# A change to a kernel

A Trainium2 kernel in Tile for eight cores. Each change is traced through the code before it is run; then its result is given, and at the end why.

## The inputs

From the reference program:

~~~python
D_MODEL = 1024
BATCH = 1
SEQ = 128
DEPTH = 2
DEC_BATCH = 1
DEC_SEQ = 128
PAST_LEN = 128
GRID_W = 64
N_MIXERS = 2
N_ATTN_LAYERS = (DEPTH + N_MIXERS - 1) // N_MIXERS
N_CONV_LAYERS = DEPTH // N_MIXERS
N_HEADS = 8
HEAD_DIM = 64
V_DIM = 2 * HEAD_DIM
ROPE_THETA = 10000.0
Q_BLOCK = 128
CONV_WIDTH = 31
N_EXPERTS = 16
N_GROUPS = 4
EXPERTS_PER_GROUP = N_EXPERTS // N_GROUPS
TOP_K = 2
D_EXPERT = 512
EPS = 1e-6
kernel_name = 'hybrid_diffattn_conformer_moe_prefix_dit_step'
~~~

The reference program's inputs, by name, type and shape, before any split over the cores:

~~~text
x_prompt: bfloat16 [1, 128, 1024]
x_sample: bfloat16 [1, 128, 1024]
cache_k: bfloat16 [1, 1, 128, 8, 128]
cache_v: bfloat16 [1, 1, 128, 8, 128]
c: bfloat16 [1, 1024]
c_ctx: bfloat16 [1024]
norm1_g: bfloat16 [2, 1024]
norm2_g: bfloat16 [2, 1024]
ada_w: bfloat16 [2, 1024, 6144]
ada_b: bfloat16 [2, 6144]
attn_w_qkv: bfloat16 [1, 1024, 3072]
attn_w_o: bfloat16 [1, 1024, 1024]
attn_lambda_q1: bfloat16 [1, 64]
attn_lambda_k1: bfloat16 [1, 64]
attn_lambda_q2: bfloat16 [1, 64]
attn_lambda_k2: bfloat16 [1, 64]
attn_subln_g: bfloat16 [1, 128]
conv_w_pw1: bfloat16 [1, 1024, 2048]
conv_b_pw1: bfloat16 [1, 2048]
conv_w_dw: bfloat16 [1, 31, 1024]
conv_b_dw: bfloat16 [1, 1024]
conv_ln_g: bfloat16 [1, 1024]
conv_ln_b: bfloat16 [1, 1024]
conv_w_pw2: bfloat16 [1, 1024, 1024]
conv_b_pw2: bfloat16 [1, 1024]
router_w: bfloat16 [1024, 16]
router_bias: bfloat16 [16]
moe_w_gate: bfloat16 [2, 16, 1024, 512]
moe_w_up: bfloat16 [2, 16, 1024, 512]
moe_w_down: bfloat16 [2, 16, 512, 1024]
final_norm_g: bfloat16 [1024]
~~~

## The kernel

This version passes the check below. Parts that the changes do not touch are left out, as marked.

~~~python
import math
import numpy as np
import concourse.bass as bass
import ml_dtypes
from concourse import mybir
ALL = ("core_a", "core_b", "hbm")
RG = [list(range(8))]
BF = mybir.dt.bfloat16
F32 = mybir.dt.float32
ACT = mybir.ActivationFunctionType
ALU = mybir.AluOpType
AX = mybir.AxisListType
EPS = 1e-6
def input_shard_spec():
    return {
        "x_prompt": (None, ALL, None),
        "x_sample": (None, ALL, None),
        "cache_k": (None, None, None, ALL, None),
        "cache_v": (None, None, None, ALL, None),
        "ada_w": (None, None, ALL),
        "ada_b": (None, ALL),
        "conv_w_dw": (None, None, ALL),
# ... lines 23 to 27 left out
def _rope_consts():
# ... lines 29 to 33 left out
    C = np.zeros((128, 128), np.float32)
    S = np.zeros((128, 128), np.float32)
    R = np.zeros((128, 128), np.float32)
# ... lines 37 to 39 left out
        S[d] = sin[:, ax, f]
# ... lines 41 to 45 left out
def _bcast(ap, shape):
    return ap.broadcast_to(shape)
def kernel(tc, ins, outs):
# ... lines 49 to 56 left out
    thr_np = np.broadcast_to(np.tile(thr.reshape(1, 16), (1, 4)), (32, 64)).copy()
# ... lines 58 to 69 left out
    with es:
        W = es.enter_context(tc.sbuf_pool(name="W", bufs=1))
        P = es.enter_context(tc.sbuf_pool(name="P", bufs=1))
        PS = es.enter_context(tc.psum_pool(name="PS", bufs=2))
        def ps_misc(shape, dt, name):
            return PS.tile(shape, dt, name=name, tag="misc", bufs=2)
        def ps_gu(shape, dt, name):
            return PS.tile(shape, dt, name=name, tag="gu", bufs=3)
        ps_w = PS.tile([128, 512], F32, name="ps_w", tag="warm", bufs=1)
        def warm(n, after, w, cols=512):
            with tc.issue_after(after.ins):
                for _ in range(n):
                    nc.tensor.matmul(ps_w[:, 0:cols], lhsT=w[:, 0:128], rhs=w[:, 0:cols], start=True, stop=True)
        def ps_y(shape, dt, name):
            return PS.tile(shape, dt, name=name, tag="y", bufs=2)
        SYNC = mybir.DependencyInfo(mybir.DependencyClass.Sync, mybir.DependencyReason.DATA)
        NOSYNC = mybir.DependencyInfo(mybir.DependencyClass.NoSync, mybir.DependencyReason.DATA)
        bulk_q = []
        gates = []
        def gate(inst):
            gates.append(inst)
        def bulk(dst, src, depth=3):
            d = nc.sync.dma_start(out=dst, in_=src)
            if not bulk_q:
                for f in (first[0], first[2]):
                    tc.add_manual_dep(d.ins, f.ins.name, NOSYNC, reason="order")
            if bulk_q:
                tc.add_manual_dep(d.ins, bulk_q[-1].ins.name, NOSYNC, reason="order")
            if len(bulk_q) >= depth:
                tc.add_manual_dep(d.ins, bulk_q[-depth].ins.name, SYNC, reason="depth")
            while gates:
                tc.add_manual_dep(d.ins, gates.pop().ins.name, SYNC, reason="gate")
            bulk_q.append(d)
        x_nat = P.tile([32, 1024], BF, name="x_nat", tag="nat")
        cond_r = P.tile([16, 128], BF, name="cond_r")
        cb = P.tile([128, 160], BF, name="cb")
# ... lines 106 to 112 left out
        ident = cb[:, 0:128]
        tabl = P.tile([1, 2], F32, name="tabl")
        nc.vector.memset(tabl[:], 0.0)
        cf = P.tile([128, 512], F32, name="cf")
# ... lines 117 to 119 left out
        VA = P.tile([45, 128], BF, name="VA")
        VB = P.tile([66, 128], BF, name="VB")
        vrow = {}
        off = [0, 45]
        def vload(t, name, src, n, eng=nc.sync):
            V = (VA, VB)[t]
            base = (0, 45)[t]
            eng.dma_start(out=V[off[t] - base : off[t] - base + n, :], in_=src)
            vrow[name] = off[t]
            off[t] += n
        nc.scalar.activation(out=tabl[:], in_=tabl[:], func=ACT.Tanh)
        ada = [W.tile([128, 8, 768], BF, name=f"ada{l}", tag=f"ada{l}") for l in range(2)]
# ... lines 132 to 139 left out
        wqkv = W.tile([128, 8, 3, 128], BF, name="wqkv", tag="wqkv")
        qkvv = ins["attn_w_qkv"][0].rearrange("(k p) (c n) -> p k c n", p=128, c=3)
        def load_qkv(c):
            for h in range(2):
                bulk(wqkv[:, 4 * h : 4 * h + 4, c, :], qkvv[:, 4 * h : 4 * h + 4, c, bass.ds(pid * 128, 128)])
        load_qkv(0)
        load_qkv(1)
        ck = P.tile([128, 128], BF, name="ck")
        cv = P.tile([128, 128], BF, name="cv")
        lamr = P.tile([1, 256], BF, name="lamr")
        def load_sq(w, src, ks=range(8)):
            v = src.rearrange("(k p) n -> p k n", p=128)
            for k in ks:
                bulk(w[:, k, :], v[:, k, :])
        wg, wu, wd = {}, {}, {}
        def load_gu(l, e):
            tg = "A" if (l, e) in ((0, 0), (1, 1)) else f"{l}{e}"
            wg[l, e] = W.tile([128, 8, 512], BF, name=f"wg{l}{e}", tag="wg" + tg)
            wu[l, e] = W.tile([128, 8, 512], BF, name=f"wu{l}{e}", tag="wu" + tg)
            gv = ins["moe_w_gate"][l, e].rearrange("(k p) n -> p k n", p=128)
            uv = ins["moe_w_up"][l, e].rearrange("(k p) n -> p k n", p=128)
            for w, v in ((wg[l, e], gv), (wu[l, e], uv)):
                for k in range(0, 8, 2):
                    bulk(w[:, k : k + 2, :], v[:, k : k + 2, :])
        def load_d(l, e):
            tg = "A" if (l, e) in ((0, 0), (1, 1)) else f"{l}{e}"
            wd[l, e] = W.tile([128, 4, 1024], BF, name=f"wd{l}{e}", tag="wd" + tg)
            dv = ins["moe_w_down"][l, e].rearrange("(k p) n -> p k n", p=128)
            for k in range(4):
                bulk(wd[l, e][:, k, :], dv[:, k, :])
        ones_d = P.tile([128, 128], BF, name="ones_d")
        nc.vector.memset(ones_d[:], 1.0 / 1024.0)
        ones_f = P.tile([1, 128], F32, name="ones_f")
        nc.vector.memset(ones_f[:], 1.0)
        mhalf = P.tile([128, 2], F32, name="mhalf")
        nc.vector.memset(mhalf[:], -0.5)
        ones32 = P.tile([32, 128], BF, name="ones32")
        nc.vector.memset(ones32[:], 0.5)
        ysbB = [P.tile([128, 1024], BF, name=f"ysbB{l}") for l in range(2)]
        for l in range(2):
            nc.gpsimd.memset(ysbB[l][:], 0.0)
        upad = P.tile([128, 2, 158], BF, name="upad")
        nc.vector.memset(upad[:], 0.0)
        def allgather(dst, src, pattern, stream):
            with tc.collective(replica_groups=RG, shared_outs=[dst], sems=1, stream=stream) as cc:
                (recv,) = cc.sems
                inc = cc.remote_dma_broadcast_einops(dst, src, remote_sem=recv, repeat=pattern)
                cc.wait_inc(recv, inc, acquire=[dst])
        def alltoall(dst, src, pattern, stream):
            with tc.collective(replica_groups=RG, shared_outs=[dst], sems=1, stream=stream) as cc:
                (recv,) = cc.sems
                inc = cc.remote_dma_broadcast_einops(dst, src, remote_sem=recv, rearrange=pattern)
                cc.wait_inc(recv, inc, acquire=[dst])
        def load_small():
            nc.sync.dma_start(out=ck[:], in_=ins["cache_k"][0, 0, :, 0, :])
            nc.sync.dma_start(out=cv[:], in_=ins["cache_v"][0, 0, :, 0, :])
            for i, n in enumerate(["attn_lambda_q1", "attn_lambda_q2", "attn_lambda_k1", "attn_lambda_k2"]):
                nc.sync.dma_start(out=lamr[:, 64 * i : 64 * i + 64], in_=ins[n][:, :])
        ps_c = ps_misc([128, 16], BF, "ps_c")
        nc.tensor.transpose(ps_c[:], cond_r[:], ident[0:16, 0:16])
        condf = P.tile([128, 8, 2], F32, name="condf")
        cth = P.tile([128, 8, 2], F32, name="cth")
# ... lines 202 to 204 left out
        condT = P.tile([128, 8, 2, 2], BF, name="condT")
# ... lines 206 to 208 left out
        def modulation(l):
            ps = ps_misc([128, 6, 2, 2], F32, f"ps_mod{l}")
            for k in range(8):
                for j in range(6):
                    mod_mm = nc.tensor.matmul(
                        ps[:, j].rearrange("p c s -> p (c s)"), lhsT=ada[l][:, k, 128 * j : 128 * j + 128],
                        rhs=condT[:, k].rearrange("p c s -> p (c s)"), start=(k == 0 and j == 0), stop=(k == 7 and j == 5),
                    )
            own = P.tile([128, 6, 2], F32, name=f"mod_own{l}")
            b = VT[:, vrow["ada_b"] + 6 * l : vrow["ada_b"] + 6 * l + 6]
            nc.vector.scalar_tensor_tensor(
                out=own[:], in0=ps[:, :, 0, :], scalar=0.5, in1=b.unsqueeze(2).broadcast_to([128, 6, 2]),
                op0=ALU.mult, op1=ALU.add,
            )
            own_i = nc.vector.scalar_tensor_tensor(
                out=own[:], in0=ps[:, :, 1, :], scalar=0.5, in1=own[:], op0=ALU.mult, op1=ALU.add
            )
            if l == 0:
                warm(16, mod_mm, ada[0][:, 7, :])
                gate(own_i)
                load_qkv(2)
                load_small()
            return own
        def share_mod(l, own):
            al = P.tile([128, 8, 6, 2], F32, name=f"mod_all{l}")
# ... lines 234 to 236 left out
            for n, (gname, c) in enumerate([("n1g", 1), ("n2g", 4)]):
                A = P.tile([128, 8, 2], F32, name=f"modA{l}_{n}")
                g = VT[:, vrow[gname] + 8 * l : vrow[gname] + 8 * l + 8]
                nc.vector.scalar_tensor_tensor(
                    out=A[:], in0=m[:, 8 * c : 8 * c + 8, :], scalar=1.0,
                    in1=g.unsqueeze(2).broadcast_to([128, 8, 2]), op0=ALU.add, op1=ALU.mult,
                )
                res.append(A)
            mods.append(dict(
                A1=res[0][:], B1=m[:, 0:8, :], G1=m[:, 16:24, :],
                A2=res[1][:], B2=m[:, 24:32, :], G2=m[:, 40:48, :],
            ))
        ps_x = ps_misc([128, 8, 32], BF, "ps_x")
        for k in range(8):
            nc.tensor.transpose(ps_x[:, k, :], x_nat[:, 128 * k : 128 * k + 128], ident[0:32, 0:32])
        xT = P.tile([128, 8, 32], F32, name="xT0", tag="x", bufs=2)
        nc.vector.tensor_copy(out=xT[:], in_=ps_x[:])
        eye128 = P.tile([128, 128], F32, name="eye128")
        nc.gpsimd.tensor_copy(out=eye128[:], in_=ident)
        VT = P.tile([128, 111], F32, name="VT")
        def transpose_V(t):
            V, lo, n = ((VA, 0, 45), (VB, 45, 66))[t]
            ps_v = ps_misc([128, n], BF, f"ps_v{t}")
            nc.tensor.transpose(ps_v[:], V[:], ident[0:n, 0:n])
            nc.vector.tensor_copy(out=VT[:, lo : lo + n], in_=ps_v[:])
        eye_ms = P.tile([32, 32], F32, name="eye_ms")
        nc.vector.tensor_scalar(out=eye_ms[:], in0=ident[0:32, 0:32], scalar1=1.0 / 1024, scalar2=None, op0=ALU.mult)
        eye_f = P.tile([32, 32], F32, name="eye_f")
        nc.vector.tensor_copy(out=eye_f[:], in_=ident[0:32, 0:32])
        grams = []
        def rstd_tok(xt, tag):
            ps = ps_misc([32, 32], F32, "ps_ss" + tag)
            for k in range(8):
                gram = nc.tensor.matmul(ps[:], lhsT=xt[:, k, :], rhs=xt[:, k, :], start=(k == 0), stop=(k == 7))
            grams.append(gram)
            junk = P.tile([32, 32], F32, name="junk" + tag, tag="junk")
            ms = P.tile([32, 1], F32, name="ms" + tag, tag="ms")
            nc.vector.scalar_tensor_tensor(
                out=junk[:], in0=ps[:], scalar=1024.0 * EPS, in1=eye_ms[:], op0=ALU.add, op1=ALU.mult,
                accum_out=ms[:],
            )
            rs = P.tile([32, 1], F32, name="rs" + tag, tag="rs_tok")
            nc.gpsimd.tensor_tensor(out=rs[:], in0=ms[:], in1=mhalf[0:32, 0:1], op=ALU.pow)
            return rs
        rb_mm = []
        def rstd_T(xt, tag, rs=None):
            rs = rstd_tok(xt, tag) if rs is None else rs
            ps = ps_misc([128, 32], F32, "ps_rb" + tag)
            rb_mm.append(nc.tensor.matmul(ps[:], lhsT=rs[:].broadcast_to([32, 128]), rhs=eye_f[:], start=True, stop=True))
            return ps
        def b4(ap):
            return ap.unsqueeze(3).broadcast_to([128, 8, 2, 16])
        def v4(t):
            return t[:].rearrange("p k (s i) -> p k s i", s=2)
        def modulate_T(xt, A, B, tag, rs=None):
            ps = rstd_T(xt, tag, rs)
            t = P.tile([128, 8, 32], F32, name="ht" + tag, tag="ht")
            nc.vector.tensor_tensor(out=v4(t), in0=v4(xt), in1=b4(A), op=ALU.mult)
            t2 = P.tile([128, 8, 32], F32, name="xn" + tag, tag="xn")
            nc.vector.tensor_tensor(
                out=t2[:], in0=t[:], in1=ps[:].unsqueeze(1).broadcast_to([128, 8, 32]), op=ALU.mult
            )
            hb = P.tile([128, 8, 32], BF, name="hb" + tag, tag="hb", bufs=2)
            hb_i = nc.vector.tensor_tensor(out=v4(hb), in0=v4(t2), in1=b4(B), op=ALU.add)
            return t2, hb, hb_i
        ps_r0 = rstd_T(xT, "l0a")
        xr = P.tile([128, 8, 32], F32, name="xr", tag="xn")
# ... lines 304 to 308 left out
        M = mods[0]
        h1f = P.tile([128, 8, 32], F32, name="h1f", tag="ht")
        h1a = P.tile([128, 8, 32], F32, name="h1a", tag="rt")
        h1o = [P.tile([128, 8, 32], BF, name=f"h1o{p}") for p in range(2)]
        h1r = W.tile([128, 2, 8, 8, 32], BF, name="h1r", tag="wd10")
# ... lines 314 to 324 left out
        wo = W.tile([128, 8, 1024], BF, name="wo", tag="wo")
        load_sq(wo, ins["attn_w_o"][0])
        rw_b = P.tile([128, 8, 16], BF, name="rw_b")
        nc.sync.dma_start(out=rw_b[:], in_=ins["router_w"][:, :].rearrange("(k p) e -> p k e", p=128))
        rbias_b = P.tile([32, 16], BF, name="rbias_b")
# ... lines 330 to 345 left out
        with tc.issue_after(lo_i.ins):
            lprod = P.tile([1, 2, 64], F32, name="lprod")
# ... lines 348 to 350 left out
            lsum = P.tile([1, 2], F32, name="lsum")
            nc.vector.tensor_reduce(out=lsum[:], in_=lprod[:], axis=AX.X, op=ALU.add)
            lexp = P.tile([1, 2], F32, name="lexp")
            nc.scalar.activation(out=lexp[:], in_=lsum[:], func=ACT.Exp)
            nlam1 = P.tile([1, 1], F32, name="nlam1")
# ... lines 356 to 361 left out
            nlam = P.tile([128, 1], F32, name="nlam")
# ... lines 363 to 365 left out
            ckT = P.tile([128, 128], F32, name="ckT")
# ... lines 367 to 376 left out
        qk = P.tile([128, 2, 2, 128], F32, name="qk")
# ... lines 378 to 386 left out
        kv_nat = P.tile([128, 2, 128], BF, name="kv_nat")
        v_lat = P.tile([128, 128], BF, name="v_lat")
# ... lines 389 to 394 left out
        vt = P.tile([128, 2, 8, 16], BF, name="vt")
        nc.scalar.copy(out=vt[:], in_=ps_vt[:].rearrange("p r s i -> p s r i"))
# ... lines 397 to 399 left out
        nc.scalar.copy(out=kv_nat[:, 1, :], in_=ps_vn[:, 0, :])
        nc.scalar.copy(out=v_lat[:], in_=ps_vn[:, 1, :])
        rc = P.tile([128, 2, 128], F32, name="rc", tag="ht")
# ... lines 403 to 405 left out
        rs = P.tile([128, 2, 128], F32, name="rs", tag="rt")
# ... lines 407 to 409 left out
        qkr = P.tile([128, 2, 128], F32, name="qkr", tag="xn")
        nc.vector.tensor_tensor(out=qkr[:], in0=rc[:], in1=rs[:], op=ALU.add)
        def softmax(s, maps, n):
            mx = P.tile([128, 2], F32, name=f"mx{s}")
            nmx = P.tile([128, 2], F32, name=f"nmx{s}")
            sm = P.tile([128, 2], F32, name=f"sm{s}")
            rr = P.tile([128, 2], F32, name=f"rr{s}")
            ee = P.tile([128, 2, n, 128], BF, name=f"ee{s}")
# ... lines 418 to 426 left out
            aa = P.tile([128, n, 128], BF, name=f"aa{s}")
            a0 = P.tile([128, n, 128], F32, name=f"a0{s}")
# ... lines 429 to 438 left out
            aT = P.tile([128, n, 128], BF, name=f"aT{s}")
            nc.vector.tensor_copy(out=aT[:], in_=ps_a[:])
            return aT
        oT = P.tile([128, 8, 2, 16], BF, name="oT")
        def head_out(s, aT, vs):
# ... lines 444 to 446 left out
            osq = P.tile([128, 128], F32, name=f"osq{s}", tag="rt")
            orr = P.tile([128, 1], F32, name=f"orr{s}")
# ... lines 449 to 451 left out
            on = P.tile([128, 128], BF, name=f"on{s}")
# ... lines 453 to 472 left out
        with tc.issue_after(sq_i.ins):
            rw = P.tile([128, 8, 4, 2, 4], F32, name="rw")
            rbias = P.tile([32, 4, 2, 4], F32, name="rbias")
# ... lines 476 to 478 left out
        orec = P.tile([128, 8, 32], BF, name="orec")
# ... lines 480 to 483 left out
        def proj_T(w, act, tag):
            ps = ps_misc([128, 8, 32], F32, "ps_pr" + tag)
            for dt in range(8):
                for k in range(8):
                    nc.tensor.matmul(
                        ps[:, dt, :], lhsT=w[:, k, 128 * dt : 128 * dt + 128], rhs=act[:, k, :],
                        start=(k == 0), stop=(k == 7),
                    )
            return ps
        def residual(xt, ps_mix, G, tag):
            t = P.tile([128, 8, 32], F32, name="rt" + tag, tag="rt")
            nc.vector.tensor_tensor(out=v4(t), in0=ps_mix, in1=b4(G), op=ALU.mult)
            x2 = P.tile([128, 8, 32], F32, name="x" + tag, tag="x", bufs=2)
            nc.vector.tensor_tensor(out=x2[:], in0=xt[:], in1=t[:], op=ALU.add)
            return x2
        shift_r = {}
        def prep_router(l):
            bx = P.tile([128, 8, 32], F32, name=f"bx{l}", tag="rt")
            nc.vector.tensor_copy(out=v4(bx), in_=b4(mods[l]["B2"]))
            ps = ps_misc([32, 32], F32, f"ps_br{l}")
            for k in range(8):
                nc.tensor.matmul(
                    ps[:], lhsT=bx[:, k, :], rhs=rw[:, k].rearrange("p g d e -> p (g d e)"), start=(k == 0), stop=(k == 7)
                )
            shift_r[l] = P.tile([32, 32], F32, name=f"shift_r{l}")
            nc.vector.tensor_copy(out=shift_r[l][:], in_=ps[:])
# ... lines 510 to 513 left out
        xT = residual(xT, ps_mix[:].rearrange("p k (s i) -> p k s i", s=2), M["G1"], "l0b")
        def send_kv():
            ps_kn = ps_misc([128, 128], F32, "ps_kn")
            nc.tensor.transpose(ps_kn[:], qk[:, 1, 0, :], eye128[:])
            nc.scalar.copy(out=kv_nat[:, 0, :], in_=ps_kn[:])
            kvall = W.tile([128, 8, 256], BF, name="kvall", tag="wqkv")
            allgather(kvall[:], kv_nat[:].rearrange("p c n -> p (c n)"), "R p f -> S p R f", "kv")
            nc.sync.dma_start(out=outs[2][0, 0], in_=kvall[:, :, 0:128])
            nc.sync.dma_start(out=outs[3][0, 0], in_=kvall[:, :, 128:256])
        def moe(l, xT, M, during):
            T = f"m{l}"
            rs = rstd_tok(xT, T)
            t = P.tile([128, 8, 32], F32, name="ht" + T, tag="ht")
# ... lines 527 to 532 left out
            sc = P.tile([32, 4, 8], F32, name="sc" + T, tag="r_sc")
# ... lines 534 to 539 left out
            t2 = P.tile([128, 8, 32], F32, name="xn" + T, tag="xn")
# ... lines 541 to 543 left out
            hb = P.tile([128, 8, 32], BF, name="hb" + T, tag="hb", bufs=2)
            nc.vector.tensor_tensor(out=v4(hb), in0=v4(t2), in1=b4(M["B2"]), op=ALU.add)
            ps_n = ps_misc([32, 8, 128], BF, "ps_n" + T)
            hn = P.tile([32, 8, 128], BF, name="hn" + T, tag="nat")
            for k in range(8):
                tn = nc.tensor.transpose(ps_n[:, k, :], hb[:, k, :], ident)
            for q in range(2):
                nc.scalar.copy(out=hn[:, 4 * q : 4 * q + 4, :], in_=ps_n[:, 4 * q : 4 * q + 4, :])
            nc.vector.tensor_scalar(out=scf, in0=scf, scalar1=1.0, scalar2=None, op0=ALU.add)
            nc.vector.reciprocal(out=scf, in_=scf)
            sel = P.tile([32, 4, 8], F32, name="sel" + T, tag="r_sel")
# ... lines 555 to 558 left out
            pr = P.tile([32, 4, 2, 4], F32, name="pr" + T, tag="r_pr")
# ... lines 560 to 563 left out
            gsc = P.tile([32, 4], F32, name="gsc" + T, tag="r_gsc")
            nc.vector.tensor_reduce(out=gsc[:], in_=pr[:].rearrange("p g d e -> p g (d e)"), axis=AX.X, op=ALU.max)
            gd = P.tile([32, 4, 4], F32, name="gd" + T, tag="r_gd")
# ... lines 567 to 574 left out
            off_g = P.tile([32, 4], BF, name="offg" + T, tag="r_off")
            nc.vector.tensor_reduce(out=off_g[:], in_=gd[:], axis=AX.X, op=ALU.max)
            ps_k = ps_misc([32, 4], F32, "ps_k" + T)
            nc.tensor.matmul(ps_k[:], lhsT=tri, rhs=off_g[:], start=True, stop=True)
            pp = P.tile([32, 4, 32], BF, name="pp" + T, tag="r_pp")
            nc.vector.tensor_tensor(
                out=pp[:], in0=ps_k[:].unsqueeze(2).broadcast_to([32, 4, 32]),
                in1=tmc.unsqueeze(1).broadcast_to([32, 4, 32]), op=ALU.is_equal,
            )
            hs = [P.tile([128, 8, 8, 16], BF, name=f"hs{p}{T}", tag=f"hs{p}") for p in range(2)]
            ps_h = []
            for q in range(2):
                ph = ps_y([128, 4, 4, 32], F32, f"ps_h{q}{T}")
                ps_h.append(ph)
                for k in range(4):
# ... lines 590 to 592 left out
                    )
            def gather_out(p):
                last = []
                for q in range(2):
                    src = ps_h[q][:, :, :, 16 * p : 16 * p + 16].rearrange("p k g c -> p g k c")
                    for d in range(2):
                        dst = hs[p][:].rearrange("p (g d) k c -> p d g k c", d=2)[:, d, :, 4 * q : 4 * q + 4, :]
                        if q == 0:
                            last.append(nc.vector.tensor_copy(out=dst, in_=src))
                        else:
                            last.append(nc.scalar.copy(out=dst, in_=src))
                return last
            hrec = [P.tile([128, 8, 8, 16], BF, name=f"hrec{p}{T}", tag=f"hrec{p}") for p in range(2)]
            def send_h(p):
                alltoall(
                    hrec[p][:].rearrange("p r k c -> p r (k c)"), hs[p][:].rearrange("p s k c -> p s (k c)"),
                    "R p S f -> S p R f", f"h{p}{T}",
                )
# ... lines 611 to 617 left out
            df = P.tile([32, 16, 4], F32, name="df" + T, tag="r_df")
# ... lines 619 to 624 left out
            rank = P.tile([32, 16], F32, name="rank" + T, tag="r_rank")
            nc.vector.tensor_reduce(out=rank[:], in_=df[:], axis=AX.X, op=ALU.add)
            gt = P.tile([32, 4, 4], F32, name="gt" + T, tag="r_gt")
# ... lines 628 to 631 left out
            den = P.tile([32, 4], F32, name="den" + T, tag="r_den")
            nc.vector.tensor_reduce(out=den[:], in_=gt[:], axis=AX.X, op=ALU.add)
            nc.vector.reciprocal(out=den[:], in_=den[:])
            gn = P.tile([32, 4, 4], F32, name="gn" + T, tag="r_gn")
# ... lines 636 to 638 left out
            dg = P.tile([32, 4, 4, 32], BF, name="dg" + T, tag="dg")
            with tc.issue_after(hs_i[1].ins):
                nc.vector.tensor_tensor(
                    out=dg[:], in0=gn[:].unsqueeze(3).broadcast_to([32, 4, 4, 32]),
                    in1=pp[:].unsqueeze(2).broadcast_to([32, 4, 4, 32]), op=ALU.mult,
                )
# ... lines 645 to 648 left out
            gsb = P.tile([128, 8, 64], BF, name="gsb", tag="gsb")
            with tc.issue_after(hs_i[3].ins):
                nc.scalar.copy(out=gsb[:].rearrange("p r f -> p (r f)"), in_=ps_g[:])
            for _ in range(5):
                nc.tensor.matmul(
                    ps_w[:, 0:256], lhsT=ident, rhs=gsb[:].rearrange("p r f -> p (r f)")[:, 0:256], start=True, stop=True
                )
            grec = P.tile([128, 8, 2, 32], BF, name=f"grec{l}", tag=f"grec{l}")
            alltoall(grec[:].rearrange("p r e t -> p r (e t)"), gsb[:], "R p S f -> S p R f", "g" + T)
            gather_out(1)
            send_h(1)
            pd = P.tile([32, 2, 4, 2, 16], BF, name="pd" + T, tag="r_pd")
            for d in range(2):
                last_pool = nc.gpsimd.tensor_copy(
                    out=pd[:, :, :, d, :], in_=pp[:].rearrange("p g (a c) -> p a g c", a=2)
# ... lines 664 to 667 left out
            sct = P.tile([128, 2, 32], BF, name="sct" + T, tag="sct")
            nc.vector.tensor_copy(out=sct[:], in_=ps_s[:])
            fl = P.tile([1, 1], F32, name="fl" + T, tag="fl")
# ... lines 671 to 673 left out
            fli = P.tile([1, 1], mybir.dt.int32, name="fli" + T, tag=f"fli{l}")
            nc.vector.tensor_scalar(out=fli[:], in0=fl[:], scalar1=0.0, scalar2=None, op0=ALU.is_gt)
            firsts = {}
            def experts(p, ysb):
                act = P.tile([128, 2, 4, 128], BF, name=f"act{p}{T}", tag=f"act{p}")
                for e in range(2):
                    for fp in range(2):
# ... lines 681 to 685 left out
                                    firsts["mm"] = nc.tensor.matmul(
                                        pg[:, c, f2, :].rearrange("p (r t) -> p r t", r=8),
                                        lhsT=w[:, k, 128 * f : 128 * f + 128], rhs=hrec[p][:, :, k, :],
                                        start=(k == 0), stop=(k == 7),
                                    )
                        if p == 0 and e == 0 and fp == 1:
                            during[4]()
                        for fs in ((slice(0, 1), slice(1, 2)) if e == 1 and fp == 1 else (slice(0, 2),)):
                            n = fs.stop - fs.start
                            sg = P.tile([128, 2, 128], F32, name="sg", tag="sg", bufs=2)
                            ug = P.tile([128, 2, 128], F32, name="ug", tag="ug", bufs=2)
# ... lines 697 to 712 left out
                    def mms(e, q):
                        for f in range(4):
                            firsts["dmm"] = nc.tensor.matmul(
                                py[q][:], lhsT=act[:, e, f, :], rhs=wd[l, e][:, f, 256 * q : 256 * q + 256],
                                start=(e == 0 and f == 0), stop=(e == 1 and f == 3),
                            )
# ... lines 719 to 729 left out
            yrec = [P.tile([128, 1024], BF, name=f"yrec{p}{T}", tag=f"yrec{p}") for p in range(2)]
            ysbA = P.tile([128, 1024], BF, name=f"ysbA{T}", tag="ysbA")
# ... lines 732 to 749 left out
            during[3]()
            ps_sum = ps_misc([128, 8, 32], F32, "ps_sum" + T)
            for p in (0, 1):
                for dt in range(8):
# ... lines 754 to 757 left out
            return residual(xT, ps_sum[:].rearrange("p k (s i) -> p k s i", s=2), M["G2"], T)
        diag = W.tile([128, 31, 128], BF, name="diag", tag="ada0")
        bp = vrow["bpw1"]
        identh = P.tile([128, 128], BF, name="identh")
        nc.gpsimd.tensor_scalar(out=identh[:], in0=ident, scalar1=0.5, scalar2=None, op0=ALU.mult)
        def diag_pool(after):
            for w in range(1, 31, 2):
                d = nc.gpsimd.tensor_scalar(
                    out=diag[:, w, :], in0=ident, scalar1=VT[:, vrow["wdw"] + w : vrow["wdw"] + w + 1], scalar2=0.5,
                    op0=ALU.mult, op1=ALU.mult,
                )
                if w == 1:
                    tc.add_manual_dep(d.ins, after.ins.name, SYNC, reason="later")
                else:
                    tc.add_manual_dep(d.ins, prev.ins.name, NOSYNC, reason="order")
                prev = d
        def diag_act():
            for w in range(0, 31, 2):
                nc.scalar.activation(
                    out=diag[:, w, :], in_=identh[:], func=ACT.Copy, scale=VT[:, vrow["wdw"] + w : vrow["wdw"] + w + 1]
                )
        wp1 = W.tile([128, 8, 2, 128], BF, name="wp1")
        wp2 = W.tile([128, 8, 1024], BF, name="wp2")
        def loads_mid(inst):
            gate(inst)
            for k in range(8):
                bulk(ada[1][:, k, :], adav[1][:, k, :])
            p1v = ins["conv_w_pw1"][0].rearrange("(k p) (c n) -> p k c n", p=128, c=2)
            for c in range(2):
                for h in range(2):
                    bulk(wp1[:, 4 * h : 4 * h + 4, c, :], p1v[:, 4 * h : 4 * h + 4, c, bass.ds(pid * 128, 128)])
        own1 = []
        def after_down(y_inst, mm_inst):
            with tc.issue_after(mm_inst.ins):
                own1.append(modulation(1))
        cba = P.tile([128, 2], F32, name="cba")
        cbh = P.tile([128, 2], F32, name="cbh")
        def conv_bias():
            B1 = mods[1]["B1"]
            bt = P.tile([128, 8, 2, 2], BF, name="bt")
            nc.vector.tensor_copy(out=bt[:, :, 0, :], in_=B1)
            nc.vector.tensor_tensor(out=bt[:, :, 1, :], in0=B1, in1=bt[:, :, 0, :], op=ALU.subtract)
            ps = ps_misc([128, 2, 2, 2], F32, "ps_cb")
            for c in range(2):
                for k in range(8):
                    nc.tensor.matmul(
                        ps[:, c].rearrange("p h s -> p (h s)"), lhsT=wp1[:, k, c, :],
                        rhs=bt[:, k].rearrange("p h s -> p (h s)"), start=(c == 0 and k == 0), stop=(c == 1 and k == 7),
                    )
            for c, o in ((0, cba), (1, cbh)):
                nc.vector.tensor_scalar(
                    out=o[:], in0=ps[:, c, 0, :], scalar1=VT[:, bp + c : bp + c + 1], scalar2=None, op0=ALU.add
                )
                nc.vector.tensor_tensor(out=o[:], in0=o[:], in1=ps[:, c, 1, :], op=ALU.add)
            nc.vector.tensor_scalar(out=cbh[:], in0=cbh[:], scalar1=0.5, scalar2=None, op0=ALU.mult)
        def during0(pool_inst, act_inst, mm_inst):
            diag_pool(act_inst)
            with tc.issue_after(act_inst.ins):
                diag_act()
        xT = moe(0, xT, M, (loads_mid, during0, after_down, lambda: share_mod(1, own1[0]), lambda: None))
        M = mods[1]
        tb = P.tile([128, 8, 32], BF, name="tb", tag="hb", bufs=2)
        tb_i = nc.vector.tensor_tensor(out=v4(tb), in0=v4(xT), in1=b4(M["A1"]), op=ALU.mult)
        gate(tb_i)
        load_sq(wp2, ins["conv_w_pw2"][0])
        def bv(name):
            return VT[:, vrow[name] : vrow[name] + 8].unsqueeze(2).broadcast_to([128, 8, 32])
        def v4b(name):
            return (
                VT[:, vrow[name] : vrow[name] + 8].unsqueeze(2).unsqueeze(3).broadcast_to([128, 8, 2, 16])
            )
        hall = P.tile([128, 8, 8, 32], BF, name="hallc")
        allgather(
            hall[:].rearrange("p r k t -> p r (k t)"), tb[:].rearrange("p k t -> p (k t)"), "R p f -> S p R f", "hc"
        )
        with tc.issue_after(tb_i.ins):
            ps_rc = rstd_T(xT, "l1a")
        with tc.issue_after(rb_mm[-1].ins):
            prep_router(1)
            conv_bias()
        warm(8, rb_mm[-1], wo[:, 0, :], 256)
        rc_own = P.tile([128, 32], F32, name="rc_own")
        nc.vector.tensor_copy(out=rc_own[:], in_=ps_rc[:])
        rc_all = P.tile([128, 8, 32], F32, name="rc_all", tag="xn")
        allgather(rc_all[:], rc_own[:], "R p f -> S p R f", "rc")
        ps_a = ps_gu([128, 2, 128], F32, "ps_ca")
        ps_g = ps_gu([128, 2, 128], F32, "ps_cg")
        hv = hall[:].rearrange("p r k (s i) -> p k s r i", s=2)
        for c, ps in ((1, ps_g), (0, ps_a)):
            for k in range(8):
                for s in range(2):
                    nc.tensor.matmul(
# ... lines 850 to 853 left out
        def r4(ap):
            return ap.rearrange("p s (r i) -> p s r i", r=8)
        th = P.tile([128, 2, 128], F32, name="th", tag="rt")
        nc.vector.tensor_tensor(out=r4(th[:]), in0=r4(ps_g[:]), in1=rv4, op=ALU.mult)
        for s in range(2):
            nc.scalar.activation(out=th[:, s], in_=th[:, s], func=ACT.Tanh, bias=cbh[:, s : s + 1], scale=0.5)
        nc.vector.tensor_scalar(out=th[:], in0=th[:], scalar1=1.0, scalar2=None, op0=ALU.add)
        ca = P.tile([128, 2, 128], F32, name="ca", tag="ht")
        nc.vector.tensor_tensor(out=r4(ca[:]), in0=r4(ps_a[:]), in1=rv4, op=ALU.mult)
        for s in range(2):
            up_i = nc.vector.scalar_tensor_tensor(
                out=upad[:, s, 15:143], in0=ca[:, s], scalar=cba[:, s : s + 1], in1=th[:, s], op0=ALU.add, op1=ALU.mult
            )
        with tc.issue_after(up_i.ins):
            xbias = P.tile([128, 8, 32], F32, name="xbias", tag="h", bufs=2)
            nc.vector.tensor_tensor(out=v4(xbias), in0=b4(M["G1"]), in1=v4b("bpw2"), op=ALU.mult)
            nc.vector.tensor_tensor(out=xbias[:], in0=xbias[:], in1=xT[:], op=ALU.add)
            gh = P.tile([128, 8, 2], F32, name="gh")
            nc.vector.tensor_scalar(out=gh[:], in0=M["G1"], scalar1=0.5, scalar2=None, op0=ALU.mult)
        ps_cv = ps_gu([128, 2, 128], F32, "ps_cv")
        for w in range(31):
            nc.tensor.matmul(
                ps_cv[:], lhsT=diag[:, w, :], rhs=upad[:, :, w : w + 128], start=(w == 0), stop=(w == 30)
            )
        csb = P.tile([128, 8, 2, 16], BF, name="csb")
        csb_i = nc.vector.tensor_scalar(
            out=csb[:].rearrange("p r s i -> p s r i"), in0=ps_cv[:].rearrange("p s (r i) -> p s r i", r=8),
            scalar1=VT[:, vrow["bdw"] : vrow["bdw"] + 1], scalar2=None, op0=ALU.add,
        )
        gate(csb_i)
        load_gu(1, 0)
        load_gu(1, 1)
        load_d(1, 0)
        load_d(1, 1)
        crec = P.tile([128, 8, 32], BF, name="crec")
# ... lines 889 to 892 left out
        xcb = P.tile([128, 8, 32], BF, name="xcb", tag="hb", bufs=2)
# ... lines 894 to 896 left out
        xc = P.tile([128, 8, 32], F32, name="xc", tag="h", bufs=2)
# ... lines 898 to 901 left out
        xcn = P.tile([128, 8, 32], F32, name="xcn", tag="xn")
        xcg = P.tile([128, 8, 32], F32, name="xcg", tag="ht")
        nc.vector.tensor_tensor(out=xcg[:], in0=xc[:], in1=bv("lng"), op=ALU.mult)
# ... lines 905 to 908 left out
        us = P.tile([128, 8, 32], BF, name="us")
        uth = P.tile([128, 8, 32], F32, name="uth", tag="ht")
# ... lines 911 to 913 left out
        xT = residual(xbias, ps_mix[:].rearrange("p k (s i) -> p k s i", s=2), gh[:], "l1b")
        xT = moe(1, xT, M, (lambda i: None, lambda a, b, c: None, lambda a, b: None, lambda: None, send_kv))
        rs_f = rstd_tok(xT, "fin")
        yb = P.tile([128, 8, 32], BF, name="yb", tag="hb", bufs=2)
        nc.vector.tensor_tensor(out=yb[:], in0=xT[:], in1=bv("fg"), op=ALU.mult)
        yn = P.tile([32, 1024], BF, name="yn", tag="nat")
        for h in range(2):
# ... lines 921 to 928 left out
        yall2 = W.tile([32, 2, 8, 512], BF, name="yall", tag="wo")
# ... lines 930 to 939 left out
~~~

## The check

Each version is built for the chip and then run in the instruction-level simulator with its race detector on. The run must end, and the outputs must be finite and agree with the reference within bounds. A version can fail by a data race, a semaphore race, a deadlock, NaN or inf, wrong values, a read of memory that it has not written, or a refusal by the build. The simulator fills memory that was never written with NaN and refuses most reads of bytes that still belong to an earlier tile. Tile gives a tile its slot at its first write; tiles of one tag take their slots in the order in which the code first writes them, while other ready work may be reordered; a deadlock over slots is found when the kernel is built.

## Change 1, to the kernel above

~~~diff
--- before.py
+++ after.py
@@ -100,7 +100,12 @@
             while gates:
                 tc.add_manual_dep(d.ins, gates.pop().ins.name, SYNC, reason="gate")
             bulk_q.append(d)
-        x_nat = P.tile([32, 1024], BF, name="x_nat", tag="nat")
+        nat = P.tile([128, 1024], BF, name="nat")
+        nc.vector.memset(nat[32:64, :], 0.0)
+        nc.vector.memset(nat[64:128, :], 0.0)
+        x_nat = nat[0:32, :]
+        pp = P.tile([128, 4, 32], BF, name="pp")
+        nc.vector.memset(pp[:], 0.0)
         cond_r = P.tile([16, 128], BF, name="cond_r")
         cb = P.tile([128, 160], BF, name="cb")
         first = [
@@ -206,6 +211,7 @@
         nc.vector.tensor_copy(out=condT[:, :, 0, :], in_=condf[:])
         nc.vector.tensor_tensor(out=condT[:, :, 1, :], in0=condf[:], in1=condT[:, :, 0, :], op=ALU.subtract)
         mods = []
+        mod_i = []
         def modulation(l):
             ps = ps_misc([128, 6, 2, 2], F32, f"ps_mod{l}")
             for k in range(8):
@@ -237,11 +243,12 @@
             for n, (gname, c) in enumerate([("n1g", 1), ("n2g", 4)]):
                 A = P.tile([128, 8, 2], F32, name=f"modA{l}_{n}")
                 g = VT[:, vrow[gname] + 8 * l : vrow[gname] + 8 * l + 8]
-                nc.vector.scalar_tensor_tensor(
+                i = nc.vector.scalar_tensor_tensor(
                     out=A[:], in0=m[:, 8 * c : 8 * c + 8, :], scalar=1.0,
                     in1=g.unsqueeze(2).broadcast_to([128, 8, 2]), op0=ALU.add, op1=ALU.mult,
                 )
                 res.append(A)
+            mod_i.append(i)
             mods.append(dict(
                 A1=res[0][:], B1=m[:, 0:8, :], G1=m[:, 16:24, :],
                 A2=res[1][:], B2=m[:, 24:32, :], G2=m[:, 40:48, :],
@@ -263,7 +270,7 @@
         nc.vector.tensor_scalar(out=eye_ms[:], in0=ident[0:32, 0:32], scalar1=1.0 / 1024, scalar2=None, op0=ALU.mult)
         eye_f = P.tile([32, 32], F32, name="eye_f")
         nc.vector.tensor_copy(out=eye_f[:], in_=ident[0:32, 0:32])
-        grams = []
+        grams, junks = [], []
         def rstd_tok(xt, tag):
             ps = ps_misc([32, 32], F32, "ps_ss" + tag)
             for k in range(8):
@@ -271,10 +278,10 @@
             grams.append(gram)
             junk = P.tile([32, 32], F32, name="junk" + tag, tag="junk")
             ms = P.tile([32, 1], F32, name="ms" + tag, tag="ms")
-            nc.vector.scalar_tensor_tensor(
+            junks.append(nc.vector.scalar_tensor_tensor(
                 out=junk[:], in0=ps[:], scalar=1024.0 * EPS, in1=eye_ms[:], op0=ALU.add, op1=ALU.mult,
                 accum_out=ms[:],
-            )
+            ))
             rs = P.tile([32, 1], F32, name="rs" + tag, tag="rs_tok")
             nc.gpsimd.tensor_tensor(out=rs[:], in0=ms[:], in1=mhalf[0:32, 0:1], op=ALU.pow)
             return rs
@@ -544,11 +551,11 @@
             hb = P.tile([128, 8, 32], BF, name="hb" + T, tag="hb", bufs=2)
             nc.vector.tensor_tensor(out=v4(hb), in0=v4(t2), in1=b4(M["B2"]), op=ALU.add)
             ps_n = ps_misc([32, 8, 128], BF, "ps_n" + T)
-            hn = P.tile([32, 8, 128], BF, name="hn" + T, tag="nat")
+            hn = nat[:].rearrange("p (k n) -> p k n", k=8)
             for k in range(8):
                 tn = nc.tensor.transpose(ps_n[:, k, :], hb[:, k, :], ident)
             for q in range(2):
-                nc.scalar.copy(out=hn[:, 4 * q : 4 * q + 4, :], in_=ps_n[:, 4 * q : 4 * q + 4, :])
+                nc.scalar.copy(out=hn[0:32, 4 * q : 4 * q + 4, :], in_=ps_n[:, 4 * q : 4 * q + 4, :])
             nc.vector.tensor_scalar(out=scf, in0=scf, scalar1=1.0, scalar2=None, op0=ALU.add)
             nc.vector.reciprocal(out=scf, in_=scf)
             sel = P.tile([32, 4, 8], F32, name="sel" + T, tag="r_sel")
@@ -576,9 +583,8 @@
             nc.vector.tensor_reduce(out=off_g[:], in_=gd[:], axis=AX.X, op=ALU.max)
             ps_k = ps_misc([32, 4], F32, "ps_k" + T)
             nc.tensor.matmul(ps_k[:], lhsT=tri, rhs=off_g[:], start=True, stop=True)
-            pp = P.tile([32, 4, 32], BF, name="pp" + T, tag="r_pp")
             nc.vector.tensor_tensor(
-                out=pp[:], in0=ps_k[:].unsqueeze(2).broadcast_to([32, 4, 32]),
+                out=pp[0:32], in0=ps_k[:].unsqueeze(2).broadcast_to([32, 4, 32]),
                 in1=tmc.unsqueeze(1).broadcast_to([32, 4, 32]), op=ALU.is_equal,
             )
             hs = [P.tile([128, 8, 8, 16], BF, name=f"hs{p}{T}", tag=f"hs{p}") for p in range(2)]
@@ -640,7 +646,7 @@
             with tc.issue_after(hs_i[1].ins):
                 nc.vector.tensor_tensor(
                     out=dg[:], in0=gn[:].unsqueeze(3).broadcast_to([32, 4, 4, 32]),
-                    in1=pp[:].unsqueeze(2).broadcast_to([32, 4, 4, 32]), op=ALU.mult,
+                    in1=pp[0:32].unsqueeze(2).broadcast_to([32, 4, 4, 32]), op=ALU.mult,
                 )
             ps_g = ps_misc([128, 512], F32, "ps_g" + T)
             nc.tensor.matmul(
@@ -649,18 +655,19 @@
             gsb = P.tile([128, 8, 64], BF, name="gsb", tag="gsb")
             with tc.issue_after(hs_i[3].ins):
                 nc.scalar.copy(out=gsb[:].rearrange("p r f -> p (r f)"), in_=ps_g[:])
-            for _ in range(5):
-                nc.tensor.matmul(
-                    ps_w[:, 0:256], lhsT=ident, rhs=gsb[:].rearrange("p r f -> p (r f)")[:, 0:256], start=True, stop=True
-                )
             grec = P.tile([128, 8, 2, 32], BF, name=f"grec{l}", tag=f"grec{l}")
             alltoall(grec[:].rearrange("p r e t -> p r (e t)"), gsb[:], "R p S f -> S p R f", "g" + T)
-            gather_out(1)
+            hs1_i = gather_out(1)
+            if l == 0:
+                for _ in range(7):
+                    nc.tensor.matmul(
+                        ps_w[:, 0:256], lhsT=ident, rhs=hs[1][:, 6:8].rearrange("p r k c -> p (r k c)"), start=True, stop=True
+                    )
             send_h(1)
             pd = P.tile([32, 2, 4, 2, 16], BF, name="pd" + T, tag="r_pd")
             for d in range(2):
                 last_pool = nc.gpsimd.tensor_copy(
-                    out=pd[:, :, :, d, :], in_=pp[:].rearrange("p g (a c) -> p a g c", a=2)
+                    out=pd[:, :, :, d, :], in_=pp[0:32].rearrange("p g (a c) -> p a g c", a=2)
                 )
             ps_s = ps_misc([128, 2, 32], BF, "ps_s" + T)
             for a in range(2):
@@ -749,19 +756,29 @@
             alltoall(yrec[1][:], ysbB[l][:], "R (S i) f -> S (R i) f", "yB" + T)
             during[3]()
             ps_sum = ps_misc([128, 8, 32], F32, "ps_sum" + T)
+            for _ in range(9):
+                nc.tensor.matmul(ps_w[:, 0:256], lhsT=ident, rhs=wo[:, 0, 0:256], start=True, stop=True)
             for p in (0, 1):
                 for dt in range(8):
                     nc.tensor.matmul(
                         ps_sum[:, dt, :], lhsT=yrec[p][:, 128 * dt : 128 * dt + 128], rhs=sct[:, p, :],
                         start=(p == 0 and dt == 0), stop=(p == 1 and dt == 7),
                     )
+            if l == 0:
+                with tc.issue_after(mod_i[1].ins):
+                    return residual(xT, ps_sum[:].rearrange("p k (s i) -> p k s i", s=2), M["G2"], T)
             return residual(xT, ps_sum[:].rearrange("p k (s i) -> p k s i", s=2), M["G2"], T)
         diag = W.tile([128, 31, 128], BF, name="diag", tag="ada0")
         bp = vrow["bpw1"]
         identh = P.tile([128, 128], BF, name="identh")
         nc.gpsimd.tensor_scalar(out=identh[:], in0=ident, scalar1=0.5, scalar2=None, op0=ALU.mult)
+        NPE = 22
+        wdh = P.tile([128, 31], F32, name="wdh")
         def diag_pool(after):
-            for w in range(1, 31, 2):
+            nc.gpsimd.tensor_scalar(
+                out=wdh[:], in0=VT[:, vrow["wdw"] : vrow["wdw"] + 31], scalar1=0.5, scalar2=None, op0=ALU.mult
+            )
+            for w in range(1, NPE, 2):
                 d = nc.gpsimd.tensor_scalar(
                     out=diag[:, w, :], in0=ident, scalar1=VT[:, vrow["wdw"] + w : vrow["wdw"] + w + 1], scalar2=0.5,
                     op0=ALU.mult, op1=ALU.mult,
@@ -772,7 +789,7 @@
                     tc.add_manual_dep(d.ins, prev.ins.name, NOSYNC, reason="order")
                 prev = d
         def diag_act():
-            for w in range(0, 31, 2):
+            for w in range(0, NPE, 2):
                 nc.scalar.activation(
                     out=diag[:, w, :], in_=identh[:], func=ACT.Copy, scale=VT[:, vrow["wdw"] + w : vrow["wdw"] + w + 1]
                 )
@@ -800,7 +817,7 @@
             ps = ps_misc([128, 2, 2, 2], F32, "ps_cb")
             for c in range(2):
                 for k in range(8):
-                    nc.tensor.matmul(
+                    mm = nc.tensor.matmul(
                         ps[:, c].rearrange("p h s -> p (h s)"), lhsT=wp1[:, k, c, :],
                         rhs=bt[:, k].rearrange("p h s -> p (h s)"), start=(c == 0 and k == 0), stop=(c == 1 and k == 7),
                     )
@@ -810,6 +827,7 @@
                 )
                 nc.vector.tensor_tensor(out=o[:], in0=o[:], in1=ps[:, c, 1, :], op=ALU.add)
             nc.vector.tensor_scalar(out=cbh[:], in0=cbh[:], scalar1=0.5, scalar2=None, op0=ALU.mult)
+            return mm
         def during0(pool_inst, act_inst, mm_inst):
             diag_pool(act_inst)
             with tc.issue_after(act_inst.ins):
@@ -818,8 +836,6 @@
         M = mods[1]
         tb = P.tile([128, 8, 32], BF, name="tb", tag="hb", bufs=2)
         tb_i = nc.vector.tensor_tensor(out=v4(tb), in0=v4(xT), in1=b4(M["A1"]), op=ALU.mult)
-        gate(tb_i)
-        load_sq(wp2, ins["conv_w_pw2"][0])
         def bv(name):
             return VT[:, vrow[name] : vrow[name] + 8].unsqueeze(2).broadcast_to([128, 8, 32])
         def v4b(name):
@@ -831,13 +847,16 @@
             hall[:].rearrange("p r k t -> p r (k t)"), tb[:].rearrange("p k t -> p (k t)"), "R p f -> S p R f", "hc"
         )
         with tc.issue_after(tb_i.ins):
-            ps_rc = rstd_T(xT, "l1a")
-        with tc.issue_after(rb_mm[-1].ins):
-            prep_router(1)
-            conv_bias()
-        warm(8, rb_mm[-1], wo[:, 0, :], 256)
+            rc_tok = rstd_tok(xT, "l1a")
+        with tc.issue_after(grams[-1].ins), tc.issue_after(junks[-1].ins):
+            cb_i = conv_bias()
+        with tc.issue_after(cb_i.ins):
+            ps_rc = rstd_T(xT, "l1a", rc_tok)
+        warm(2, rb_mm[-1], wo[:, 0, :], 256)
         rc_own = P.tile([128, 32], F32, name="rc_own")
-        nc.vector.tensor_copy(out=rc_own[:], in_=ps_rc[:])
+        rc_i = nc.vector.tensor_copy(out=rc_own[:], in_=ps_rc[:])
+        gate(rc_i)
+        load_sq(wp2, ins["conv_w_pw2"][0])
         rc_all = P.tile([128, 8, 32], F32, name="rc_all", tag="xn")
         allgather(rc_all[:], rc_own[:], "R p f -> S p R f", "rc")
         ps_a = ps_gu([128, 2, 128], F32, "ps_ca")
@@ -846,7 +865,7 @@
         for c, ps in ((1, ps_g), (0, ps_a)):
             for k in range(8):
                 for s in range(2):
-                    nc.tensor.matmul(
+                    pw_mm = nc.tensor.matmul(
                         ps[:, s, :].rearrange("p (r i) -> p r i", r=8), lhsT=wp1[:, k, c, :],
                         rhs=hv[:, k, s], start=(k == 0 and s == 0), stop=(k == 7 and s == 1),
                     )
@@ -857,29 +876,42 @@
         nc.vector.tensor_tensor(out=r4(th[:]), in0=r4(ps_g[:]), in1=rv4, op=ALU.mult)
         for s in range(2):
             nc.scalar.activation(out=th[:, s], in_=th[:, s], func=ACT.Tanh, bias=cbh[:, s : s + 1], scale=0.5)
-        nc.vector.tensor_scalar(out=th[:], in0=th[:], scalar1=1.0, scalar2=None, op0=ALU.add)
         ca = P.tile([128, 2, 128], F32, name="ca", tag="ht")
         nc.vector.tensor_tensor(out=r4(ca[:]), in0=r4(ps_a[:]), in1=rv4, op=ALU.mult)
-        for s in range(2):
-            up_i = nc.vector.scalar_tensor_tensor(
-                out=upad[:, s, 15:143], in0=ca[:, s], scalar=cba[:, s : s + 1], in1=th[:, s], op0=ALU.add, op1=ALU.mult
-            )
-        with tc.issue_after(up_i.ins):
+        nc.vector.tensor_tensor(
+            out=ca[:], in0=ca[:], in1=cba[:].unsqueeze(2).broadcast_to([128, 2, 128]), op=ALU.add
+        )
+        up_i = nc.vector.scalar_tensor_tensor(
+            out=upad[:, :, 15:143], in0=th[:], scalar=1.0, in1=ca[:], op0=ALU.add, op1=ALU.mult
+        )
+        acc = P.tile([128, 2, 128], F32, name="acc", tag="ht")
+        for w in range(NPE, 31):
+            v, sc1 = upad[:, :, w : w + 128], wdh[:, w : w + 1]
+            if w == NPE:
+                acc_i = nc.vector.tensor_scalar(out=acc[:], in0=v, scalar1=sc1, scalar2=None, op0=ALU.mult)
+            else:
+                acc_i = nc.vector.scalar_tensor_tensor(
+                    out=acc[:], in0=v, scalar=sc1, in1=acc[:], op0=ALU.mult, op1=ALU.add
+                )
+        ps_cv = ps_gu([128, 2, 128], F32, "ps_cv")
+        for w in range(NPE):
+            cv_mm = nc.tensor.matmul(
+                ps_cv[:], lhsT=diag[:, w, :], rhs=upad[:, :, w : w + 128], start=(w == 0), stop=(w == NPE - 1)
+            )
+        csb = P.tile([128, 8, 2, 16], BF, name="csb")
+        csb_i = nc.vector.scalar_tensor_tensor(
+            out=csb[:].rearrange("p r s i -> p s r i"), in0=ps_cv[:].rearrange("p s (r i) -> p s r i", r=8),
+            scalar=VT[:, vrow["bdw"] : vrow["bdw"] + 1], in1=acc[:].rearrange("p s (r i) -> p s r i", r=8),
+            op0=ALU.add, op1=ALU.add,
+        )
+        with tc.issue_after(cv_mm.ins), tc.issue_after(csb_i.ins):
+            prep_router(1)
+        with tc.issue_after(csb_i.ins):
             xbias = P.tile([128, 8, 32], F32, name="xbias", tag="h", bufs=2)
             nc.vector.tensor_tensor(out=v4(xbias), in0=b4(M["G1"]), in1=v4b("bpw2"), op=ALU.mult)
             nc.vector.tensor_tensor(out=xbias[:], in0=xbias[:], in1=xT[:], op=ALU.add)
             gh = P.tile([128, 8, 2], F32, name="gh")
             nc.vector.tensor_scalar(out=gh[:], in0=M["G1"], scalar1=0.5, scalar2=None, op0=ALU.mult)
-        ps_cv = ps_gu([128, 2, 128], F32, "ps_cv")
-        for w in range(31):
-            nc.tensor.matmul(
-                ps_cv[:], lhsT=diag[:, w, :], rhs=upad[:, :, w : w + 128], start=(w == 0), stop=(w == 30)
-            )
-        csb = P.tile([128, 8, 2, 16], BF, name="csb")
-        csb_i = nc.vector.tensor_scalar(
-            out=csb[:].rearrange("p r s i -> p s r i"), in0=ps_cv[:].rearrange("p s (r i) -> p s r i", r=8),
-            scalar1=VT[:, vrow["bdw"] : vrow["bdw"] + 1], scalar2=None, op0=ALU.add,
-        )
         gate(csb_i)
         load_gu(1, 0)
         load_gu(1, 1)
@@ -901,7 +933,8 @@
         ps_rl = rstd_T(xcb, "ln")
         xcn = P.tile([128, 8, 32], F32, name="xcn", tag="xn")
         xcg = P.tile([128, 8, 32], F32, name="xcg", tag="ht")
-        nc.vector.tensor_tensor(out=xcg[:], in0=xc[:], in1=bv("lng"), op=ALU.mult)
+        with tc.issue_after(junks[-1].ins):
+            nc.vector.tensor_tensor(out=xcg[:], in0=xc[:], in1=bv("lng"), op=ALU.mult)
         nc.vector.tensor_tensor(
             out=xcn[:], in0=xcg[:], in1=ps_rl[:].unsqueeze(1).broadcast_to([128, 8, 32]), op=ALU.mult
         )
@@ -916,7 +949,7 @@
         rs_f = rstd_tok(xT, "fin")
         yb = P.tile([128, 8, 32], BF, name="yb", tag="hb", bufs=2)
         nc.vector.tensor_tensor(out=yb[:], in0=xT[:], in1=bv("fg"), op=ALU.mult)
-        yn = P.tile([32, 1024], BF, name="yn", tag="nat")
+        yn = nat[0:32, :]
         for h in range(2):
             ps_f = ps_y([32, 4, 128], BF, f"ps_f{h}")
             for k in range(4):
~~~

### Trace

1. Hunks, in order.
 - `nat` [128,1024] BF replaces the tag-"nat" tiles; rows 32:64 and 64:128 are zeroed, `x_nat = nat[0:32, :]`. `pp` [128,4,32] becomes one tile, zeroed whole.
 - `mod_i` and `junks` collect instructions.
 - `hn` is a view of `nat`; `pp` and `hn` writes go to partitions 0:32.
 - The `gsb` warm matmuls go; seven on `hs[1][:, 6:8]` come for l == 0.
 - Nine warm matmuls on `wo` come before `ps_sum`; the l == 0 residual follows `mod_i[1]`.
 - `NPE = 22`, `wdh` [128,31]; `diag` is filled for w < 22.
 - `conv_bias` returns its last matmul and moves before `ps_rc`; `prep_router(1)` moves after `csb`; `wp2` loads are gated on `rc_i`.
 - The gating math is refactored; taps 22 to 30 go to VectorE in `acc` (tag "ht"); `csb` adds `acc`.
 - `xcg` is ordered after a junk; `yn = nat[0:32, :]`.

2. Does anyone read `nat` rows 32:128 or `pp` rows 32:128 unwritten? The two memsets cover 32:64 and 64:128, and `nc.vector.memset(pp[:], 0.0)` covers all of `pp`. Rows 0:32 of `nat` come from the load, then from `nc.scalar.copy(out=hn[0:32, ...])`, then from the `yn` writes. The gather matmul's operand lines are left out; with `hn` and `pp` taken over 128 partitions, rows 32:128 add 0 × 0. The sum is unchanged.

3. Is there an ordering hole from sharing one `nat`? Former slot handovers become plain WAR and RAW on one tile: transposes of `x_nat` read before the layer-0 copies, the layer-0 gather reads before layer 1 writes, and so on. Tile tracks these by access history. Since `nat` has its own tag, no slot wait remains. The same holds for `pp`: `dg`, `pd` and the gather matmul of layer 0 read before layer 1's `is_equal` writes. `pp[0:32]` keeps shape [32,4,32] in the `dg` and `pd` uses.

4. Warm matmuls on `hs[1]`: [128,8,8,16] sliced 6:8 is 2·8·16 = 256 columns, equal to `ps_w[:, 0:256]`. Who writes slots 6 and 7? In `gather_out(1)`, g = 3 with d = 0 and 1, k 0:4 on VectorE and 4:8 on ScalarE; both precede the matmuls in the code. `ps_w` is only written, in order, by TensorE, in its own bank.

5. Warm matmuls on `wo`: are they legal in moe(1), given `yall2` has tag "wo"? `yall2` is first written after moe(1) in code order, so its slot waits for the last of these reads, and they need nothing from `yall2`. No cycle. `ps_sum` is first written afterwards.

6. `mod_i[1]`: does it exist at that point? In moe(0), `during[3]()` runs `share_mod(1, own1[0])`, appending index 1, before the residual; index 0 came with `mods[0]`. Could the order edge cycle? The edge makes VectorE do the residual after modA1_1. That needs the layer-1 modulation exchange, which takes `own1`, not the new xT. It closes.

7. Diagonals: `range(1, 22, 2)` gives 1..21, `range(0, 22, 2)` gives 0..20; together 0..21, exactly what `for w in range(NPE)` reads. Flags: start at 0, stop at 21. `wdh` columns 22..30 come from `VT[:, wdw + 0..30] * 0.5`, written in `diag_pool`, called from layer 0. `diag` entries carry the same 0.5.

8. Values of the gate. Before: (ca + cba)·(tanh + 1). After: `ca` gains `cba` broadcast over the last dim, indexed by s as before, and `up_i` computes (th + 1.0)·ca. Same product. Tap 22 starts `acc` as `upad[:, :, 22:150]`·wdh, tap 26 adds 26:154, tap 30 adds 30:158, the end of `upad`. `csb` = (ps_cv + bias) + acc. FP32 accumulation keeps accuracy.

9. Tag "ht": `ca` then `acc` then `xcg`, `bufs=1`. `acc`'s first write reads `upad`, hence follows `up_i`, the last reader of `ca`; `xcg` waits for `csb_i`. Tag "rt": `th` now precedes `bx`; `th` dies at `up_i`, and `bx` follows `csb_i`. No cycle.

10. PSUM "misc", two slots: ps_ss(l1a), ps_cb, ps_rb(l1a), ps_br1. ps_cb takes slot 1; ps_rb takes slot 0 once the junk instruction has read ps_ss. conv_bias matmuls follow the last gram and its VectorE work follows that junk, so VectorE never waits behind its own successor. `ps_rb` needs `rc_tok` from GpSimd, which needs only `ms`. ps_br1 takes slot 1 after the `cba` and `cbh` reads. `shift_r[1]` is written before moe(1) is traced.

11. Bulk queue: `gate(rc_i)` makes the first `wp2` load wait for the `rc_own` copy, which needs no bulk load after `wp1`; the later expert loads wait on `csb_i`, which does not read `wp2`. The chain advances.

12. Operand legality. GpSimd's `wdh` op touches SBUF only. `csb` has one PSUM input, `ps_cv`, and `acc` in SBUF; its scalar is FP32. Its output "p s r i" has three free dims with steps 16, 32 and 1, which do not merge, while the printed `scalar_tensor_tensor` calls of the old code use at most two. Is a third refused? The Trainium skill says the plain two-tensor layout holds three 3-D patterns and no immediate, but does not give the layout of this instruction. The question stays open, as a risk of refusal.

13. Space: `nat` keeps 2 KiB per partition, `pp` 256 bytes, `wdh` adds about 128, and `acc` shares a slot. Growth is negligible.

14. Weighing: no race, stale read, cycle or wrong value follows from the printed lines. The riskiest new access is the gather over 128 partitions, closed by the memsets of `nat` and `pp`; the remaining doubt is the three-dim output of `csb`, where a refusal would come at the build. The forecast is a pass.

Verdict before the run: it passes the check (chance of passing: 77 in 100).

### Result

The version was refused by the build.

~~~text
AssertionError: scalar_tensor_tensor: out lowers to [[256, 128], [16, 2], [32, 8], [1, 16]], which has 3 free dimensions of more than one element; the compiler back end takes at most two besides the partition dimension (contiguous dimensions merge: slice or rearrange the operand so that they do, or issue one scalar_tensor_tensor per outer index) (the compiler back end: "ScalarTensorTensor instruction requires 2D or 3D inputs")
~~~

## Trying a fix

Step 12 of the trace found this. The message's [16, 2], [32, 8], [1, 16] are the s, r and i dims of `csb` in the order "p s r i", one more than the two allowed. A repair issues one instruction per s; the other printed calls keep two.

~~~diff
--- before.py
+++ after.py
@@ -900,9 +900,10 @@
             )
         csb = P.tile([128, 8, 2, 16], BF, name="csb")
-        csb_i = nc.vector.scalar_tensor_tensor(
-            out=csb[:].rearrange("p r s i -> p s r i"), in0=ps_cv[:].rearrange("p s (r i) -> p s r i", r=8),
-            scalar=VT[:, vrow["bdw"] : vrow["bdw"] + 1], in1=acc[:].rearrange("p s (r i) -> p s r i", r=8),
-            op0=ALU.add, op1=ALU.add,
-        )
+        for s in range(2):
+            csb_i = nc.vector.scalar_tensor_tensor(
+                out=csb[:, :, s, :], in0=ps_cv[:, s, :].rearrange("p (r i) -> p r i", r=8),
+                scalar=VT[:, vrow["bdw"] : vrow["bdw"] + 1], in1=acc[:, s, :].rearrange("p (r i) -> p r i", r=8),
+                op0=ALU.add, op1=ALU.add,
+            )
         with tc.issue_after(cv_mm.ins), tc.issue_after(csb_i.ins):
             prep_router(1)
~~~

Each output becomes [32, 8], [1, 16], two free dims, and each input is a contiguous run of 128. The two halves write all of `csb` with the same values. `csb_i` now names only the second half; the gate and the order edges hang on that one, while data dependencies and the slot of `acc` cover both. No tile or byte is added. What remains is a fault that the refusal hid, such as a slot cycle or a left-out operand of the gather. Chance of passing: 83 in 100.

The patched version was refused by the build.

~~~text
ValueError: Not enough space for pool "P" with 69.90625 kb per partition, max_allocated=0 in MemoryType.SB. There was 69.84375 kb per partition left
Pool allocated at kernel.py:72
~~~

### A second try, on top of the first

The first fault is gone; the space fault that it hid now shows, and step 13's "negligible" fails. Pool "P" wants 69.90625 kb per partition, 71584 bytes, against 69.84375 kb, 71520: 64 bytes too many. `nat` and `pp` are as large as the tags "nat" and "r_pp" that they replace, and `acc` fits the 1024 bytes of tag "ht". The growth is `wdh`: 31 fp32 columns are 124 bytes, 128 padded. Only columns 22 to 30 are read, 9 columns or 36 bytes, 64 padded. That alone would fill the pool exactly. A repair has to free 64 bytes or more; placing the 9 columns in the 64-byte slot of `condf`, last read for `condT` in the printed lines, frees all 128. Dropping taps would touch the purpose instead.

~~~diff
--- before.py
+++ after.py
@@ -203,5 +203,5 @@
         ps_c = ps_misc([128, 16], BF, "ps_c")
         nc.tensor.transpose(ps_c[:], cond_r[:], ident[0:16, 0:16])
-        condf = P.tile([128, 8, 2], F32, name="condf")
+        condf = P.tile([128, 8, 2], F32, name="condf", tag="cw")
         cth = P.tile([128, 8, 2], F32, name="cth")
         pcv = ps_c[:].rearrange("p (s k) -> p k s", s=2)
@@ -774,8 +774,8 @@
         nc.gpsimd.tensor_scalar(out=identh[:], in0=ident, scalar1=0.5, scalar2=None, op0=ALU.mult)
         NPE = 22
-        wdh = P.tile([128, 31], F32, name="wdh")
+        wdh = P.tile([128, 31 - NPE], F32, name="wdh", tag="cw")
         def diag_pool(after):
             nc.gpsimd.tensor_scalar(
-                out=wdh[:], in0=VT[:, vrow["wdw"] : vrow["wdw"] + 31], scalar1=0.5, scalar2=None, op0=ALU.mult
+                out=wdh[:], in0=VT[:, vrow["wdw"] + NPE : vrow["wdw"] + 31], scalar1=0.5, scalar2=None, op0=ALU.mult
             )
             for w in range(1, NPE, 2):
@@ -887,5 +887,5 @@
         acc = P.tile([128, 2, 128], F32, name="acc", tag="ht")
         for w in range(NPE, 31):
-            v, sc1 = upad[:, :, w : w + 128], wdh[:, w : w + 1]
+            v, sc1 = upad[:, :, w : w + 128], wdh[:, w - NPE : w - NPE + 1]
             if w == NPE:
                 acc_i = nc.vector.tensor_scalar(out=acc[:], in0=v, scalar1=sc1, scalar2=None, op0=ALU.mult)
~~~

The total falls by 128 to 71456 bytes, 64 under the limit. Column w - 22 holds half of tap w, so the values stay. The write of `wdh` waits for the last read of `condf`, which precedes the first modulation and needs nothing from the convolution, so no cycle follows. The risks are a later reader of `condf` in a left-out line, which is unlikely, and a slot cycle or race that both refusals hid. Chance of passing: 84 in 100.

The patched version passed the check.

The run confirms both repairs in the check; the patched version was not run on a chip. The patch cures the refusal and the overflow. It gives up the single `csb` instruction and ties `wdh` to the slot of `condf`; all nine VectorE taps stay. The smaller `wdh` and its shared tag were run together only, so neither is proven alone. By the count above, the smaller `wdh` in a slot of its own would also have fitted, with no byte to spare; that version was not built.

## Why change 1 failed

The rule that decides the first refusal comes from the message: `scalar_tensor_tensor` takes at most two free dimensions of more than one element besides the partition dimension, counted after merging. The old `tensor_scalar` wrote the same pattern of `csb` and passed, so the opcode protected it.

The second refusal has its own rule: the padded slots of a pool, one set per tag, must together fit the bytes that are left per partition. Before the change there was no `wdh`, and the pool fitted.

On a chip. The build refuses this version, so no program exists and nothing reaches a chip.

The trace in hindsight. Step 12 reached the exact place and the right arithmetic, yet left the question open, and step 14 still forecast a pass. Printed evidence made a refusal more likely, without proving it. The old code met three-dimension patterns with `tensor_tensor` (`pp` broadcast to [32, 4, 4, 32] in the `dg` product, with steps 32, 0 and 1) and with `tensor_scalar` (the old `csb`), while its printed `scalar_tensor_tensor` operands stay at two or fewer, such as `ps[:, :, 0, :]` in `modulation` with [4, 6], [1, 2]. The three-pattern layout without an immediate hinted that a scalar leaves less room; the limit itself comes from the build's message.

Step 13 counted the new bytes rightly and then called them negligible, without the room left in pool "P". The printed lines do not give that room, so the step could not close the question. It could have seen that `wdh` holds 31 columns while the taps read nine. Step 14 then wrongly named the output of `csb` as the only remaining doubt: the space in pool "P" was a second one.

To carry over. When a change adds a `scalar_tensor_tensor` or puts one in place of another opcode, lower each tensor operand and count the free dimensions of more than one element left after merging: by the build's message this opcode takes at most two. Where the room left in a pool is not known, no new or enlarged slot is negligible; a tile that fits the slot of a tag already there adds nothing.
